# A change to a kernel

A Trainium2 kernel in raw Bass. Each change is traced through the code before it is run; then its result is given, and at the end why.

## The inputs

From the reference program:

~~~python
D_MODEL = 1024
BATCH = 1
SEQ = 512
DEPTH = 2
HEAD_DIM = 64
A_HEADS = 8
A_KV_HEADS = 2
B_HEADS = 8
B_KV_HEADS = 2
IDX_HEADS = 8
IDX_DIM = 64
WINDOW = 128
BLOCK = 128
TOPK_MAX = 256
ROPE_THETA = 10000.0
D_FF = ((-(-8 * D_MODEL // 3)) + 255) // 256 * 256
ALPHA = (2.0 * DEPTH) ** 0.25
BETA = (8.0 * DEPTH) ** -0.25
A_Q = A_HEADS * HEAD_DIM
A_KV = A_KV_HEADS * HEAD_DIM
B_Q = B_HEADS * HEAD_DIM
B_KV = B_KV_HEADS * HEAD_DIM
I_Q = IDX_HEADS * IDX_DIM
I_K = IDX_DIM
I_W = IDX_HEADS
_PIECES = [A_Q, A_KV, A_KV, B_Q, B_KV, B_KV, I_Q, I_K]
SPLITS = [int(v) for v in np.cumsum(_PIECES)]
D_IN = SPLITS[-1] + I_W
kernel_name = "hybrid_swa_sink_dsa_deepnorm_adaln"
_drawn_inputs = setup_inputs
def setup_inputs(seed: int = 0) -> dict:
    key = jax.random.key(seed)
    ks = jax.random.split(key, 20)
    f32 = jnp.float32
    nrm = lambda k, shape, s: jax.random.normal(k, shape, f32) * s
    x = nrm(ks[0], (BATCH, SEQ, D_MODEL), 1.0)
    c = nrm(ks[1], (BATCH, D_MODEL), 1.0)
    offset = jax.random.randint(ks[2], (BATCH, 1), 0, 1024, dtype=jnp.int32)
    positions = offset + jnp.arange(SEQ, dtype=jnp.int32)[None, :]
    w_ada = nrm(ks[3], (DEPTH, D_MODEL, 6 * D_MODEL), 0.5 * D_MODEL ** -0.5)
    b_ada = nrm(ks[4], (DEPTH, 6 * D_MODEL), 0.01)
    col_scale = np.ones((D_IN,), np.float32)
    col_scale[SPLITS[1]:SPLITS[2]] = BETA
    col_scale[SPLITS[4]:SPLITS[5]] = BETA
    w_in = nrm(ks[5], (DEPTH, D_MODEL, D_IN), D_MODEL ** -0.5) * jnp.asarray(col_scale)
    attn_sinks = nrm(ks[6], (DEPTH, A_HEADS), 1.0)
    g_a = 1.0 + nrm(ks[7], (DEPTH, A_Q), 0.02)
    g_b = 1.0 + nrm(ks[8], (DEPTH, B_Q), 0.02)
    w_o = nrm(ks[9], (DEPTH, A_Q + B_Q, D_MODEL), BETA * (A_Q + B_Q) ** -0.5)
    ln1_g = 1.0 + nrm(ks[10], (DEPTH, D_MODEL), 0.02)
    ln1_b = nrm(ks[11], (DEPTH, D_MODEL), 0.02)
    w_gate = nrm(ks[12], (DEPTH, D_MODEL, D_FF), D_MODEL ** -0.5)
    w_up = nrm(ks[13], (DEPTH, D_MODEL, D_FF), D_MODEL ** -0.5)
    w_down = nrm(ks[14], (DEPTH, D_FF, D_MODEL), BETA * D_FF ** -0.5)
    ln2_g = 1.0 + nrm(ks[15], (DEPTH, D_MODEL), 0.02)
    ln2_b = nrm(ks[16], (DEPTH, D_MODEL), 0.02)
    return {"x": x, "c": c, "positions": positions, "w_ada": w_ada, "b_ada": b_ada,
            "w_in": w_in, "attn_sinks": attn_sinks, "g_a": g_a, "g_b": g_b, "w_o": w_o,
            "ln1_g": ln1_g, "ln1_b": ln1_b, "w_gate": w_gate, "w_up": w_up, "w_down": w_down,
            "ln2_g": ln2_g, "ln2_b": ln2_b}
def setup_inputs(seed=0):
    import zlib
    import numpy as np
    out = dict(_drawn_inputs(seed))
    spreads = {}
    factors = {'attn_sinks': 4.013, 'g_a': 6.032, 'g_b': 5.72}
    for name, (base, spread) in spreads.items():
        noise = np.random.default_rng([zlib.crc32(name.encode()), seed]).standard_normal(out[name].shape)
        drawn = base * np.exp(spread * noise) if base else spread * noise
        out[name] = __import__('jax').numpy.asarray(drawn.astype(out[name].dtype))
    for name, factor in factors.items():
        out[name] = (out[name] * factor).astype(out[name].dtype)
    return out
~~~

## The kernel

This version passes the check below. Parts that the changes do not touch are left out, as marked.

~~~python
from collections import namedtuple
from contextlib import ExitStack
import numpy as np
import concourse.bass as bass
from concourse import mybir
F32 = mybir.dt.float32
F32R = mybir.dt.float32r
I32 = mybir.dt.int32
ALU = mybir.AluOpType
ACT = mybir.ActivationFunctionType
P = 128
D_MODEL, SEQ, DEPTH = 1024, 512, 2
HD = 64
HEADS = 8
KV_HEADS = 2
PAIRS = HEADS // KV_HEADS
TOPK = min(256, SEQ // 4)
D_FF = ((-(-8 * D_MODEL // 3)) + 255) // 256 * 256
ALPHA = (2.0 * DEPTH) ** 0.25
LN_EPS, RMS_EPS = 1e-5, 1e-6
ROPE_THETA = 10000.0
T = SEQ // P
KD = D_MODEL // P
HALF = D_MODEL // 2
FC = D_FF // P
FG = (12, FC - 12)
PW = 1024
CW = (512, 328, 512, 256, 512)
CK = (2, 2, 2, 4, 2)
CP = tuple(KD // k for k in CK)
C0P = tuple(sum(CP[:c]) for c in range(5))
WO_P = sum(CP)
GU_P = (WO_P + 8, WO_P + 8 + 2 * FG[0] + FG[0])
DN_P = (GU_P[0] + 2 * FG[0], GU_P[1] + 2 * FG[1])
NP = DN_P[1] + FG[1]
RING = 4
assert NP % RING == 0 and NP == 92 and D_MODEL == 1024 and SEQ == 512
PHASES = [(C0P[c], CP[c]) for c in range(5)] + [(WO_P, 4), (WO_P + 4, 4)]
for _g in range(2):
    PHASES += [(DN_P[_g], FG[_g] // 2), (DN_P[_g] + FG[_g] // 2, FG[_g] // 2)]
WO0, WO1, DN00, DN01, DN10, DN11 = range(5, 11)
BANKS = {0: 0, 1: 4, 2: 0, 3: 0, WO0: 0, WO1: 4, DN00: 0, DN01: 4, DN10: 4, DN11: 0}
GU_BANK = (4, 0)
Run = namedtuple("Run", "l g f0 n")
RUNS = (Run(0, 1, 0, FG[1]), Run(1, 0, 4, FG[0] - 4), Run(1, 1, 0, FG[1]))
UNIT_ROWS = HALF
COLS = SEQ // 2
A_BANK, C_BANK, E_BANK, GU_TEMP = (0, 1), (5, 2), (4, 3), (6, 7)
T3_BANKS = (2, 3)
def own_units(n):
    units = [("G1", 0), ("X", 0)]
    for f in range(n):
        units += [("S4", f - 1)] if f > 0 else []
        units += [("X", f + 1)] if f + 1 < n else []
# ... lines 55 to 61 stand in the diff
SC_W = 1152
P_RING = 4
QB_BANK = 5
QB_FREE = 40
REDUCE_AT = 36
PAIRS_FROM = 48
PT_RING = 4
DVE_HEADS = (3, 7)
LAG_T, LAG_V = 3, 5
LAG_NORM, LAG_ROOT, LAG_SCALE, LAG_Y, LAG_SPLIT = 6, 7, 8, 11, 12
QB_FRONT = 3
QB_STEPS = (None,) * QB_FRONT + (1,) + tuple(4 + 5 * n // 2 for n in range((T - 1) * CP[4]))
ROPE_AT = tuple(QB_STEPS[CP[4] * t + CP[4] - 1] + 2 for t in range(T))
QB_AT = (9, 21, 30, 45)
ASIDE = range(2 * KD + 4, 3 * KD)
WO_AT = (42, 47, 52, 57)
GATE_AT = 63
GAIN_AT = (39, 44, 49, 54, 58, 60, 62, 64)
AFFINE_AT = (4, 8, 18, 28)
EARLY_ROUNDS = 2
INDEX_ROUNDS = 3
ROUNDS_AT = {1: [5 * n // 2 for n in range(TOPK // 8 - EARLY_ROUNDS)],
             2: [8, 12, 16, 19, 24, 26, 29] + [39, 41, 43, 46, 48, 50, 52],
             3: [1 + 13 * n // 4 for n in range(TOPK // 8 - EARLY_ROUNDS - INDEX_ROUNDS)]}
ROUND_TILES = {i: [t for t in IDX_TILES if i in ROUNDS_AT[t]] for i in range(64)}
MASKS_AT = {36: (1,), 41: (3,), 54: (2,)}
SH1, SC1, SH2, SC2, GT1, GT2 = range(6)
ADA_ORDER = ((0, SH1), (0, SC1), (0, SH2), (0, GT1), (0, SC2), (1, SH1), (1, SC1), (1, SH2), (1, SC2),
             (0, GT2), (1, GT1), (1, GT2))
ADA_COLUMNS = 8
SUM_FIRST = ((1, 3, 5, 7), (8, 9, 10))
VECTOR_FIRST = ((0, 2, 4, 6), (11, 12, 13, 14, 15))
MOD_WIDE = (P, 64)
TAKEN = -3.3e38
CUT = -3.1e38
NEG = -1.0e38
def keys_of(unit):
    kind, t = unit
    lo = max(t - 1, 0) * P if kind == "A" else 0
    return lo, (t + 1) * P
def build_trunk(nc, x, x_t, c_col, positions, inv_freq, weights, w_ada, b_ada, b_gate, ln_col, ln_row, sinks, g_col, out):
    with ExitStack() as ctx:
        def sb(name, shape, dt=F32, on=ctx):
            return on.enter_context(nc.sbuf_tensor(name, shape, dt))
        def sem(name):
            return ctx.enter_context(nc.semaphore(name))
        bank = [ctx.enter_context(nc.psum_tensor(f"bank{i}", [P, 512], F32)) for i in range(8)]
        w_raw = sb("w_raw", [P, RING, PW])
        w_hi = sb("w_hi", [P, RING, PW], F32R)
        w_lo = sb("w_lo", [P, RING, PW], F32R)
        xs = sb("xs", [P, T, D_MODEL])
        with ExitStack() as behind:
            hT_hi_raw = sb("hT_hi_raw", [P, KD, SEQ], on=behind)
            hT_lo_raw = sb("hT_lo_raw", [P, KD, SEQ], on=behind)
            t4_lo = sb("t4_lo", [P, KD // 2, COLS], F32R, on=behind)
            sb("ada_slots", [P, RING - 2, PW], on=behind)
            t1_lo_slot = sb("t1_lo_slot", [P, KD // 2, COLS], F32R, on=behind)
            t4_hi = sb("t4_hi", [P, KD // 2, COLS], F32R, on=behind)
            t1_hi_acc = sb("t1_hi_acc", [P, KD // 2, COLS], F32R, on=behind)
            t2_hi = sb("t2_hi", [P, KD // 2, COLS], F32R, on=behind)
            sb("gate_row", [P, PW], on=behind)
            t1_hi_row = sb("t1_hi_row", [P, KD // 2, COLS], F32R, on=behind)
            t1_lo_row = sb("t1_lo_row", [P, KD // 2, COLS], F32R, on=behind)
        hT_hi = sb("hT_hi", [P, KD, SEQ], F32R)
        hT_lo = sb("hT_lo", [P, KD, SEQ], F32R)
        scratch = sb("scratch", [P, PW])
        ada_w = sb("ada_w", [P, RING, PW])
        ada_acc = sb("ada_acc", [P, 2, PW])
        gt_row = sb("gt_row", [P, D_MODEL])
        g_row = sb("g_row", [P, D_MODEL])
        b_row = sb("b_row", [P, D_MODEL])
        ident = sb("ident", [P, P])
        ones = sb("ones", [P, P])
        band = sb("band", [P, 2 * P])
        cos_t = sb("cos_t", [P, T, HD])
        sin_t = sb("sin_t", [P, T, HD])
        cc = sb("cc", [P, 2, KD])
        modb = sb("modb", [P, 6 * DEPTH, KD])
        mod = sb("mod", [P, 6 * DEPTH, KD])
        mod_sum = sb("mod_sum", [P, KD])
# ... lines 142 to 254 left out
        sink_diff = sem("sink_diff")
        sink_exp = sem("sink_exp")
# ... lines 257 to 282 left out
        mod_summed = sem("mod_summed")
        mod_reduced = sem("mod_reduced")
        gate_in = [sem("gate_in0"), sem("gate_in1")]
        gt_spread = sem("gt_spread")
        gt_taken = sem("gt_taken")
        dve_step = sem("dve_step")
        rope_angle = sem("rope_angle")
        rope_table = sem("rope_table")
        t_raw = sem("t_raw")
        t_step = sem("t_step")
        t_hi_ready = sem("t_hi_ready")
        t_lo_ready = sem("t_lo_ready")
        weights_summed = sem("weights_summed")
        unit_hi = sem("unit_hi")
        unit_lo = sem("unit_lo")
        p1_done = sem("p1_done")
        p2_done = sem("p2_done")
        p3_done = sem("p3_done")
        p4_done = sem("p4_done")
        p5_done = sem("p5_done")
        p6_done = sem("p6_done")
        p7_done = sem("p7_done")
        c_seeded = sem("c_seeded")
        p16_taken = sem("p16_taken")
        p167_taken = sem("p167_taken")
        x_summed = sem("x_summed")
        gate2_summed = sem("gate2_summed")
        up2_summed = sem("up2_summed")
        silu1_done = sem("silu1_done")
        gu1_ready = sem("gu1_ready")
        def mod_column(g, k, n):
            b, at = (2 + k // 4, (k % 4) * P) if g == 0 else (6, k * 64)
            return bank[b][:, at:at + n]
        def ring_place(n):
            return n if n < ASIDE[0] else n - len(ASIDE)
        def ring_lap(n):
            return (ring_place(n) - 2 * KD) // RING + 1
        def columns_to(g):
            return sum(v not in (GT1, GT2) for _, v in ADA_ORDER[:g + 1])
        def acc_of(g):
            return g % 2 if g < 5 else int(g not in (9, 11))
        def converted(l, p):
            return l * NP + p + 1
        def used(l, p):
            return RING + l * NP + p + 1
        def gained(p):
            l, j = p // NP, (p % NP - WO_P) % 4
            return [(slice(kk * 512, (kk + 1) * 512), gcol[:, l, j // 2, (2 * j + kk) % 4:(2 * j + kk) % 4 + 1])
                    for kk in range(2)]
        def slot(l, p):
            return (l * NP + p) % RING
        def place(q, t):
            return WO0_ORDER.index(t) if q == WO0 else t
        def wait_phase(eng, l, q, t):
            if place(q, t) < T - 1:
                eng.wait_ge(tile_done, l * 33 + 3 * q + place(q, t) + 1)
            else:
                eng.wait_ge(piece_used, used(l, PHASES[q][0] + PHASES[q][1] - 1))
        def dve_chunks(stage, t):
            return 0 if stage > 0 and t < 2 else 4
        def scaled_dve(stage, t):
            return t + 1 if stage == 0 else T + 2 * (stage - 1) + max(t - 1, 0)
        def x_columns(stage, t, b0, k):
            if stage == 0:
                return xs[:, t, k * P:(k + 1) * P]
            return bank[b0 + 2 * (t % 2) + k // 4][:, (k % 4) * P:(k % 4 + 1) * P]
        def h_part(stage, t):
            return gt_row if stage == 0 and t % 2 else scratch
        def parts_free(eng, stage, t):
            back = 2 if stage == 0 else 1
            if stage > 0 or t >= back:
                eng.wait_ge(h_hi, at_tile(stage, t) - back)
                eng.wait_ge(h_lo, at_tile(stage, t) - back)
        def at_tile(stage, t):
            return T * stage + t + 1
        def at_chunk(l, c, t):
            return 20 * l + 4 * c + t + 1
        def at_evac(l, c, t):
            return at_chunk(l, c, t) - T
        def at_roped(l, c, t):
# ... lines 363 to 368 stand in the diff
            return 24 * l + 4 * (q - WO0) + t + 1
        def rs_index(l, r):
            return 16 * l + r
        def qk_bank(c, t):
            return {0: 4 + t, 2: (4, 6, 7, 4)[t], 4: 2}[c]
        def index_bank(h):
            return bank[4 + (h + 2) % 4]
        def run_of(l, g):
            return next((r for r in RUNS if (r.l, r.g) == (l, g)), None)
        def earlier(r):
            return RUNS[:RUNS.index(r)]
        def at_f(r, f):
            return sum(e.n for e in earlier(r)) + f + 1
        def at_p3(r, f):
            return sum(e.n - 1 for e in earlier(r)) + f + 1
        def at_own(r, kind, f):
            return sum(len(own_units(e.n)) for e in earlier(r)) + own_units(r.n).index((kind, f)) + 1
        def at_sum(r, kind, f):
            return sum(2 * e.n for e in earlier(r)) + 2 * f + SUMS.index(kind) + 1
        def gate_piece(r, f):
            return GU_P[r.g] + 2 * (r.f0 + f)
        def up_piece(r, f):
            return gate_piece(r, f) + 1
        def done_before(r):
            return gu_before(r.l, r.g) + r.f0
        def place7(r, kind, f):
            last = f == r.n - 1
            at = {"G1": (0, (f + 1) % 2), "U2": (3, 1) if last else (0, (f + 1) % 2), "S2": (1, 0), "G2": (1, 1),
                  "S3": (2, 0), "S1": (2, 1), "S4": (1, 0) if last else (3, 0)}[kind]
            return (at[0] + slot(r.l, gate_piece(r, 0))) % RING, at[1]
        def unit_in(w, r, kind, f):
            s, half = place7(r, kind, f)
            return w[:, s, half * HALF:(half + 1) * HALF]
        def both_in(w, r, kind, f):
            return w[:, place7(r, kind, f)[0], :]
        def y_views(r, f, w):
            halves = w_raw[:].rearrange("p s (two n) -> p (s two) n", two=2)
            g1, u2 = 2 * slot(r.l, gate_piece(r, f)), 2 * slot(r.l, up_piece(r, f - 1)) + 1
            first = "G1" if g1 < u2 else "U2"
            src = halves[:, min(g1, u2):max(g1, u2) + 1:abs(u2 - g1), :]
            assert place7(r, first, f if first == "G1" else f - 1)[1] == 0
            return src, both_in(w, r, "G1", f).rearrange("p (two n) -> p two n", two=2)
        def raw_ready(eng, l, p):
            eng.wait_ge(raw_in[slot(l, p)], 16 * ((l * NP + p) // RING + 1))
        def gu_before(l, g):
            return l * FC + g * FG[0]
        def s_bank(n):
            return bank[3 + n % 2] if n < QB_FREE else bank[(QB_BANK, 3, 4)[(n - QB_FREE) % 3]]
        def on_dve(u, h):
            return u >= 6 and h in DVE_HEADS
        dve_heads = 2 * len(DVE_HEADS)
        def wait_pT(eng, l, u, h):
            flat = [(a, b) for a in range(8) for b in range(HEADS) if (a, b) <= (u, h)]
            n_dve = sum(on_dve(a, b) for a, b in flat)
            if on_dve(u, h):
                eng.wait_ge(pT_dve, l * dve_heads + n_dve)
            else:
                eng.wait_ge(pT_act, l * (64 - dve_heads) + len(flat) - n_dve)
        def back(u, h, n):
            i = 8 * u + h - n
            return None if i < 0 else (i // 8, i % 8)
        def rope_views(c, t):
            heads = (8, 4, 8, 2, 8)[c]
            v = pk[:, t, 0:heads * HD] if c in (1, 3) else pq[:, (c // 2) % 2, t, :]
            parts = scratch if c % 2 == 0 else gt_row
            return heads, [a.rearrange("p (h d) -> p h d", h=heads)
                           for a in (v, parts[:, 0:heads * HD], parts[:, 512:512 + heads * HD])]
        def rotate(engine, c, t, src=None):
            heads, (v, a, b) = rope_views(c, t)
            if src is not None:
                v = src[:].rearrange("p (h d) -> p h d", h=heads)
            def over_heads(table):
                return table[:, t, :].unsqueeze(1).to_broadcast([P, heads, HD])
            halves = [x.rearrange("p h (two n) -> p h two n", two=2) for x in (v, b, over_heads(sin_t))]
            engine.tensor_tensor(halves[1], halves[0][:, :, ::-1, :], halves[2], ALU.mult)
            return engine.tensor_tensor(a, v, over_heads(cos_t), ALU.mult)
        def rotate_sum(engine, c, t):
            _, (v, a, b) = rope_views(c, t)
            return engine.tensor_tensor(v, a, b, ALU.add)
        block = ctx.enter_context(nc.Block())
        @block.sync
        def _(sp):
# ... lines 451 to 475 left out
        def _(pool):
# ... lines 477 to 658 left out
        def _(pe):
# ... lines 660 to 912 left out
            def pair_scores(l, u, h):
                t = UNITS[u][1]
# ... lines 915 to 922 left out
            def head_scores(l, u, h):
                kind, t = UNITS[u]
                lo, hi = keys_of(UNITS[u])
# ... lines 926 to 935 left out
                if kind == "B" and h == 0:
# ... lines 937 to 939 left out
                a = int(kind == "A")
                pe.matmul(s_bank(n)[:, 0:hi - lo], qT[:, a, h // 2, t * P:(t + 1) * P],
                          kT[:, a, h % 2, lo:hi], start=True, stop=True).then_inc(scored, 1)
            def transpose_p(l, u, h):
                lo, hi = keys_of(UNITS[u])
# ... lines 945 to 952 left out
            def head_values(l, u, h):
                kind, t = UNITS[u]
                lo, hi = keys_of(UNITS[u])
# ... lines 956 to 961 left out
                v = v_a if kind == "A" else v_b
# ... lines 963 to 992 left out
            def out_first(l, t):
                p0, n = PHASES[WO0]
                pe.wait_ge(yT_lo, at_unit(l, UNITS.index(("B", t))))
# ... lines 996 to 1318 left out
        def _(act):
# ... lines 1320 to 1332 left out
                act.wait_ge(x_transposed, at_tile(stage, t))
                if stage == 0:
                    act.wait_ge(x_in[t], 16)
                parts_free(act, stage, t)
                if t == 0 and stage % 2 == 1:
                    act.wait_ge(yT_lo, at_unit(stage // 2, 7))
                    act.wait_ge(gt_taken, 2 * (stage // 2) + 1)
                elif t == 0 and stage > 0:
                    act.wait_ge(gt_taken, stage)
                for k in range(dve_chunks(stage, t), KD):
                    m = nc.scalar.activation(h_part(stage, t)[:, k * P:(k + 1) * P],
                                             x_columns(stage, t, b0, k), ACT.Identity, scale=hcoef[:, stage, 0, k:k + 1],
                                             bias=hcoef[:, stage, 1, k:k + 1])
                m.then_inc(h_scaled_act, 1)
                convert(stage // 2, upto)
                act.wait_ge(h_scaled_act, at_tile(stage, t))
                act.wait_ge(h_scaled_dve, scaled_dve(stage, t))
                nc.scalar.activation(hT_hi[:, :, t * P:(t + 1) * P],
                                     h_part(stage, t)[:].rearrange("p (k s) -> p k s", k=KD), ACT.Copy)\
                    .then_inc(h_hi, 1)
            def evacuate(l, c, t):
                wait_phase(act, l, c, t)
                src = bank[QB_BANK if c == 4 else BANKS[c] + t]
                if c in (0, 2, 4):
                    if l == 0 and c == 2:
                        act.wait_ge(aside_summed, 3)
                    if l > 0 and c == 0:
                        act.wait_ge(qk_transposed, at_chunk(l - 1, 4, t))
                    elif l > 0 and c == 2:
                        act.wait_ge(p_transposed, 64 * l)
                    nc.scalar.activation(pq[:, (c // 2) % 2, t, :], src[:], ACT.Copy).then_inc(proj_evac, 1)
                elif c == 1:
                    if l > 0:
                        act.wait_ge(qk_transposed, at_chunk(l - 1, 3, t))
                    for d in range(2):
                        nc.scalar.activation(pk[:, t, d * HD:(d + 1) * HD], src[:, 0:HD], ACT.Copy)
                    nc.scalar.activation(pk[:, t, P:2 * P], src[:, HD:HD + P], ACT.Copy)
                    nc.scalar.activation(v_b[:, t, 0:P], src[:, HD + P:HD + 2 * P], ACT.Copy)
                    nc.scalar.activation(v_b[:, t, P:P + HD], src[:, HD + P:2 * HD + P], ACT.Copy)
                    nc.scalar.activation(wi[:, t, :], src[:, HD + 2 * P:HD + 2 * P + HEADS], ACT.Copy,
                                         scale=HEADS ** -0.5 * HD ** -0.5).then_inc(proj_evac, 1)
                else:
                    act.wait_ge(qk_transposed, at_chunk(l, 1, t))
                    nc.scalar.activation(pk[:, t, 0:P], src[:, 0:P], ACT.Copy)
                    nc.scalar.activation(v_a[:, t, 0:P], src[:, P:2 * P], ACT.Copy)
                    nc.scalar.activation(v_a[:, t, P:P + HD], src[:, P:P + HD], ACT.Copy).then_inc(proj_evac, 1)
            def scale_aside(i):
                act.wait_ge(aside_in[i], 16)
                nc.scalar.activation(aside[i], aside[i], ACT.Copy, scale=cc[:, 1, 4 + i:5 + i]).then_inc(aside_scaled, 1)
            def copy_q(l, c, t):
                act.wait_ge(qk_transposed, at_chunk(l, c, t))
                if c == 4 and t == 0:
                    act.wait_ge(idx_scored, 24 * (l + 1))
                nc.scalar.activation(qT[:, (c // 2) % 2, :, t * P:(t + 1) * P],
                                     bank[qk_bank(c, t)][:].rearrange("p (j s) -> p j s", j=4), ACT.Copy)\
                    .then_inc(qk_ready, 1)
            def copy_keys(l, c):
                act.wait_ge(qk_transposed, at_chunk(l, c, T - 1))
                if c == 1:
                    nc.scalar.activation(kiT[:], bank[4][:], ACT.Copy).then_inc(qk_ready, 1)
                for g in range(KV_HEADS):
                    half = slice(g * HD, (g + 1) * HD)
                    nc.scalar.activation(kT[half, c // 2, g, :], bank[5 if c == 1 else 0][half, :], ACT.Copy)\
                        .then_inc(qk_ready, 1 if (c, g) == (1, 0) else 2)
            def relu(l, i, h):
                act.wait_ge(idx_scored, 24 * l + 8 * i + h + 1)
                part = index_bank(h)[:, 0:(IDX_TILES[i] + 1) * P]
                nc.scalar.activation(part, part, ACT.Relu).then_inc(relu_done, 1)
            def exponential(l, u, h):
                lo, hi = keys_of(UNITS[u])
                n = 8 * u + h
                act.wait_ge(masked, at_head(l, u, h))
                p = prob[:, n % P_RING, 0:hi - lo]
                nc.scalar.activation(p, p, ACT.Exp, scale=-1.0, bias=nmax[:, u % 2, h:h + 1],
                                     accum_out=rowsum[:, u % 2, h:h + 1]).then_inc(probs, 1)
            def copy_p(l, u, h):
                lo, hi = keys_of(UNITS[u])
                act.wait_ge(p_transposed, at_head(l, u, h))
                if before := back(u, h, PT_RING):
                    act.wait_ge(av_done, at_head(l, *before))
# ... lines 1413 to 1419 stand in the diff
                nc.scalar.activation(bank[u % 2][:], y[:, u % 2, :], ACT.Square, scale=512 ** -0.5,
                                     accum_out=mean_sq[:, u % 2, :]).then_inc(y_squared, 1)
            def scale_y(l, u):
                n = rs_index(l, u)
                act.wait_ge(rs_done, n + 1)
                act.wait_ge(y_squared, at_unit(l, u))
                nc.scalar.activation(y[:, u % 2, :], y[:, u % 2, :], ACT.Copy, scale=rs_out[:, n:n + 1])\
                    .then_inc(y_ready, 1)
            def split_y(l, u):
                kind, t = UNITS[u]
                act.wait_ge(y_transposed, at_unit(l, u))
                k0 = 0 if kind == "A" else 4
                nc.scalar.activation(hT_hi[:, k0:k0 + 4, t * P:(t + 1) * P],
                                     bank[2][:].rearrange("p (k s) -> p k s", k=4), ACT.Copy).then_inc(yT_hi, 1)
            def attention(l):
                for i in range(64 + LAG_SPLIT):
                    if 0 <= i - LAG_T < 64:
                        u, h = (i - LAG_T) // 8, (i - LAG_T) % 8
                        if not on_dve(u, h):
                            copy_p(l, u, h)
                    if i < 64:
                        exponential(l, i // 8, i % 8)
                        u, h = i // 8, i % 8
                        if h == 7 and UNITS[u][0] == "A":
                            sink_weight(l, u)
                    if i - 1 in QB_STEPS[CP[4] - 1::CP[4]]:
                        evacuate(l, 4, QB_STEPS.index(i - 1) // CP[4])
                    for lag, part in ((LAG_NORM, square_y), (LAG_SCALE, scale_y), (LAG_SPLIT, split_y)):
                        if (i - lag) % 8 == 7 and i > lag:
                            part(l, (i - lag) // 8)
                    if i in QB_AT:
                        copy_q(l, 4, QB_AT.index(i))
                    if i in WO_AT:
                        convert(l, WO_P + WO_AT.index(i) + 1)
            def feed(l, g):
                p0 = GU_P[g]
                f0 = gu_before(l, g)
                s0 = slot(l, p0)
                with act.Fori(0, FG[g] // 2) as i:
                    for f in range(2):
                        act.wait_ge(piece_used, i * 4 + used(l, p0 + 2 * f))
                        nc.scalar.activation(silu_g[:, f, :], bank[GU_BANK[g] + 2 * f][:], ACT.Silu)\
                            .then_inc(gate_read, 1)
                        for j in (2 * f + 4, 2 * f + 5):
                            s = (s0 + j) % RING
                            act.wait_ge(raw_in[s], i * 16 + 16 * ((l * NP + p0 + j) // RING + 1))
                            act.wait_ge(piece_used, i * 4 + (l * NP + p0 + j + 1))
                            nc.scalar.activation(w_hi[:, s, :], w_raw[:, s, :], ACT.Copy).then_inc(hi_ready, 1)
                        act.wait_ge(gu_ready, i * 2 + (f0 + f + 1 + 2))
                        nc.scalar.activation(gu_hi[:, bass.ds(i * 2 + f, 1), :], gu[:, f:f + 1, :], ACT.Copy)\
                            .then_inc(gu_hi_ready, 1)
                conv[0] += 4 * (FG[g] // 2)
            def split_input(l, n):
                act.wait_ge(t_raw, 4 * l + T_ORDER.index(n) + 1)
                if n == 3 and l > 0:
                    act.wait_ge(piece_used, used(l, gate_piece(run_of(l, 0), 0) - 1))
                    for half in range(2):
                        m = nc.scalar.activation(t3_part(hT_hi, half), t3_raw(half), ACT.Copy)
                    m.then_inc(t_hi_ready, 1)
                    return
                if n == 0 and l > 0:
                    act.wait_ge(gt_spread, 2 * l + 2)
                hi, raw = ((t1_hi[l][:], t1_b[l]), (t2_hi[:], t2_b), (t4_hi[:], t4_b),
                           (hT_hi[(slice(None),) + b12], hT_lo_raw[(slice(None),) + b12]))[n]
                nc.scalar.activation(hi, raw, ACT.Copy).then_inc(t_hi_ready, 1)
            def feed_seven(r):
                def entry(f, s):
                    if f == 0:
                        act.wait_ge(piece_used, used(r.l, gate_piece(r, 0) - RING + s))
                def first_unit():
                    raw_ready(act, r.l, gate_piece(r, 0))
                    entry(0, 0)
                    nc.scalar.activation(unit_in(w_hi, r, "G1", 0), w_raw[:, slot(r.l, gate_piece(r, 0)), 0:HALF], ACT.Copy)\
                        .then_inc(unit_hi, 1)
                def y_unit(f):
                    raw_ready(act, r.l, up_piece(r, f - 1))
                    raw_ready(act, r.l, gate_piece(r, f))
                    act.wait_ge(p1_done, at_f(r, f - 1))
                    if f >= 2:
                        act.wait_ge(p4_done, at_f(r, f - 2))
# ... lines 1500 to 1716 left out
        def _(dve):
# ... lines 1718 to 1831 left out
                    dve.wait_ge(h_lo, at_tile(0, T - 1))
                else:
                    dve.wait_ge(roped, at_roped(0, 0, t) - 1)
                rotate(nc.vector, 0, t, bank[BANKS[0] + t]).then_inc(rotated, 1)
                dve.wait_ge(rotated, at_roped(0, 0, t))
                rotate_sum(nc.vector, 0, t).then_inc(roped, 1)
            def add_index_head(l, i, h):
                t = IDX_TILES[i]
                w = (t + 1) * P
                n = 24 * l + 8 * i + h
                dve.wait_ge(relu_done, n + 1)
                part = index_bank(h)[:, 0:w]
                sc = scores[:, SC_AT[t]:SC_AT[t] + w]
                weight = wi[:, t, h:h + 1]
                if h == 0:
                    nc.vector.tensor_scalar(sc, part, weight, None, ALU.mult).then_inc(idx_acc, 1)
                else:
                    nc.vector.scalar_tensor_tensor(out=sc, in0=part, scalar=weight, in1=sc, op0=ALU.mult, op1=ALU.add)\
                        .then_inc(idx_acc, 1)
                dve.wait_ge(idx_acc, n + 1)
                if h == HEADS - 1:
                    own = scores[:, SC_AT[t] + t * P:SC_AT[t] + w]
                    step(nc.vector.tensor_tensor(own, own, band[:, P:2 * P], ALU.add))
                    top_step[t] = steps[0]
            def top_max(t):
                sc = scores[:, SC_AT[t]:SC_AT[t] + (t + 1) * P]
                dve.wait_ge(dve_step, top_step[t])
                nc.vector.max(top8[:, t, :], sc).then_inc(dve_step, 1)
                steps[0] += 1
                top_step[t] = steps[0]
            def top_replace(t):
                sc = scores[:, SC_AT[t]:SC_AT[t] + (t + 1) * P]
                dve.wait_ge(dve_step, top_step[t])
                nc.vector.match_replace(out=sc, in_to_replace=top8[:, t, :], in_values=sc, imm_value=TAKEN)\
                    .then_inc(dve_step, 1)
                steps[0] += 1
                top_step[t] = steps[0]
            def top_rounds(r0, r1):
                for r in range(r0, r1):
                    for t in IDX_TILES:
                        top_max(t)
                    for t in IDX_TILES:
                        top_replace(t)
            def top_mask(t):
                sc = scores[:, SC_AT[t]:SC_AT[t] + (t + 1) * P]
                dve.wait_ge(dve_step, top_step[t])
                step(nc.vector.tensor_scalar(sc, sc, CUT, NEG, ALU.is_gt, ALU.mult))
            def mask_scores(l, u, h):
                kind, t = UNITS[u]
                lo, hi = keys_of(UNITS[u])
                n = 8 * u + h
                dve.wait_ge(scored, at_head(l, u, h))
                if n >= P_RING:
                    dve.wait_ge(p_transposed, at_head(l, u, h) - P_RING)
                else:
                    dve.wait_ge(qk_transposed, at_chunk(l, 2, T - 1))
                if h == 0 and u >= 2:
                    dve.wait_ge(probs, at_head(l, u - 2, 7))
                if kind == "A":
                    mask = band[:] if t > 0 else band[:, P:2 * P]
                    start = nsink[:, l, h:h + 1]
                else:
                    mask = scores[:, SC_AT[t]:SC_AT[t] + hi - lo] if t > 0 else band[:, P:2 * P]
                    start = 3.0e38
                nc.vector.tensor_tensor_reduce(out=prob[:, n % P_RING, 0:hi - lo], in0=s_bank(n)[:, 0:hi - lo],
                                               in1=mask, scale=-(HD ** -0.5), scalar=start, op0=ALU.add,
                                               op1=ALU.min, accum_out=nmax[:, u % 2, h:h + 1]).then_inc(masked, 1)
            def copy_p(l, u, h):
                lo, hi = keys_of(UNITS[u])
                dve.wait_ge(p_transposed, at_head(l, u, h))
                if before := back(u, h, PT_RING):
                    dve.wait_ge(av_done, at_head(l, *before))
                nc.vector.tensor_copy(pT[:, h % PT_RING, 0:hi - lo], bank[6 + h % 2][:, 0:hi - lo]).then_inc(pT_dve, 1)
            def sink_difference(l, u):
                dve.wait_ge(masked, at_head(l, u, 7))
                nc.vector.tensor_tensor(es[:, u % 2, :], nmax[:, u % 2, :], nsink[:, l, :], ALU.subtract)\
                    .then_inc(sink_diff, 1)
            def norm_y(l, u):
                kind, t = UNITS[u]
                b = u % 2
# ... lines 1912 to 1918 stand in the diff
                dve.wait_ge(av_done, at_head(l, u, 7))
                if u >= 2:
                    dve.wait_ge(y_transposed, at_unit(l, u - 2))
                nc.vector.tensor_tensor(y[:, b, :].rearrange("p (h d) -> p h d", h=HEADS),
                                        bank[b][:].rearrange("p (h d) -> p h d", h=HEADS),
                                        recip[:, b, :].unsqueeze(2).to_broadcast([P, HEADS, HD]), ALU.mult)\
                    .then_inc(y_normed, 1)
            def ask_root(l, u):
                n = rs_index(l, u)
                dve.wait_ge(y_squared, at_unit(l, u))
                nc.vector.tensor_scalar(rs_in[:, n:n + 1], mean_sq[:, u % 2, :], RMS_EPS, None, ALU.add)\
                    .then_inc(rs_asked, 1)
            def split_y(l, u):
                kind, t = UNITS[u]
                k0 = 0 if kind == "A" else 4
                dve.wait_ge(yT_hi, at_unit(l, u))
                cols = slice(t * P, (t + 1) * P)
                nc.vector.tensor_tensor(hT_lo[:, k0:k0 + 4, cols], bank[2][:].rearrange("p (k s) -> p k s", k=4),
                                        hT_hi[:, k0:k0 + 4, cols].bitcast(F32), ALU.subtract).then_inc(yT_lo, 1)
            def residual(l, q, t, first):
                half = (q - WO0) % 2
                cols = slice(half * HALF, (half + 1) * HALF)
                wait_phase(dve, l, q, t)
                if q == WO0 and l > 0:
                    dve.wait_ge(affine_done, at_tile(2 * l - 1, t))
                elif q == WO0:
                    dve.wait_ge(x_rows_in[t], 16)
                nc.vector.tensor_tensor(ztmp[:], bank[BANKS[q] + t][:], gt_row[:, cols], ALU.mult)\
                    .then_inc(z_done, 1)
                dve.wait_ge(z_done, at_z(l, q, place(q, t)))
                step(nc.vector.scalar_tensor_tensor(out=xs[:, t, cols], in0=xs[:, t, cols],
                                                    scalar=ALPHA if first else 1.0, in1=ztmp[:],
                                                    op0=ALU.mult, op1=ALU.add))
                if q in (WO0, WO1, DN10, DN11):
                    steps[0] += 1
                    nc.vector.bn_stats(stats[:, t, half, :], xs[:, t, cols]).then_inc(dve_step, 1)
            def moments(l, second, t):
                r = rs_index(l, 8 + 4 * second + t)
                dve.wait_ge(dve_step, steps[0])
                step(nc.vector.bn_aggr(mean_var[:, t, :], stats[:, t, :, :]))
                nc.vector.tensor_scalar(rs_in[:, r:r + 1], mean_var[:, t, 1:2], LN_EPS, None, ALU.add)\
                    .then_inc(rs_asked, 1)
            def normalise(l, second, t):
                r = rs_index(l, 8 + 4 * second + t)
                dve.wait_ge(rs_done, r + 1)
                nc.vector.tensor_scalar(xs[:, t, :], xs[:, t, :], mean_var[:, t, 0:1], rs_out[:, r:r + 1],
                                        ALU.subtract, ALU.mult).then_inc(xhat_ready, 1)
            def output_tile(t):
                r = rs_index(DEPTH - 1, 12 + t)
                dve.wait_ge(row_in, 32 * 2 * DEPTH)
                for half in range(2):
                    cols = slice(half * HALF, (half + 1) * HALF)
                    m = nc.vector.scalar_tensor_tensor(out=xs[:, t, cols], in0=xs[:, t, cols],
                                                       scalar=mean_var[:, t, 0:1], in1=g_row[:, cols],
                                                       op0=ALU.subtract, op1=ALU.mult)
                    if t == T - 1 and half == 0:
                        dve.wait_ge(last_root, 1)
                        nc.vector.reciprocal(rs_out[:, r:r + 1], rs_out[:, r:r + 1]).then_inc(rs_done, 1)
                step(m)
                dve.wait_ge(rs_done, r + 1)
                for half in range(2):
                    cols = slice(half * HALF, (half + 1) * HALF)
                    nc.vector.scalar_tensor_tensor(out=xs[:, t, cols], in0=xs[:, t, cols],
                                                   scalar=rs_out[:, r:r + 1], in1=b_row[:, cols],
                                                   op0=ALU.mult, op1=ALU.add).then_inc(out_ready, 1)
            def last_tiles(l, q, b0):
                second = int(q == DN11)
                stage = 2 * l + 1 + second
                pieces = (l, GU_P[0]) if q == WO1 else (l + 1, 0)
                def convert_next(n):
                    convert(pieces[0], pieces[1] + n)
                for t in range(T):
                    residual(l, q, t, not second)
                    moments(l, second, t)
                    if t == T - 1:
                        convert_next(2)
                    normalise(l, second, t)
                    if 0 < t < T - 1:
                        split_h(stage, t - 1)
                    if t == T - 2:
# ... lines 1999 to 2054 left out
            def attention(l):
                for i in range(64 + LAG_SPLIT):
# ... lines 2057 to 2060 left out
                    if i < 64:
                        u, h = i // 8, i % 8
                        mask_scores(l, u, h)
                        if h == 7 and UNITS[u][0] == "A":
# ... lines 2065 to 2501 left out
    before = np.concatenate([np.stack([one, zero])[None], rows[:-1]])
# ... lines 2503 to 2527 left out
~~~

## The check

Each version is built for the chip and then run in the instruction-level simulator with its race detector on. The run must end, and the outputs must be finite and agree with the reference within bounds. A version can fail by a data race, a semaphore race, a deadlock, NaN or inf, wrong values, a read of memory that it has not written, or a refusal by the build. The simulator fills memory that was never written with NaN and refuses most reads of bytes that still belong to an earlier tile. The race detector takes semaphore waits and drains, with what follows from them, as order. Queue order serves between TensorE's matmuls and transposes, except in the row-tile case below; on another engine it does not order a compute instruction's write after an earlier compute instruction's read, whatever the distance. It also counts as data races, when nothing orders them, two engines on one PSUM bank and 32-partition quadrant, reads included; two matmuls from different row tiles of one tiling mode into one bank and quadrant; and two Pool instructions in which different Q7 cores both read or both write the same 16 partitions, the cores being counted from each operand's start partition. A wait on an engine's compute instruction covers its earlier compute instructions. Most reads of SBUF or PSUM bytes last written under another tensor's name are refused, padding included.

## Change 1, to the kernel above

~~~diff
--- before.py
+++ after.py
@@ -55,7 +55,7 @@
     return units + [("S4", n - 1)]
 T_ORDER = (0, 1, 2, 3)
 SUMS = ("S2", "S4")
-UNITS = [("A", t) for t in range(T)] + [("B", 0), ("B", 1), ("B", 3), ("B", 2)]
+UNITS = [("A", 0), ("A", 1), ("B", 0), ("A", 2), ("A", 3), ("B", 1), ("B", 3), ("B", 2)]
 IDX_TILES = (3, 2, 1)
 WO0_ORDER = (0, 3, 1, 2)
 SC_AT = (None, 0, 256, 640)
@@ -363,6 +363,8 @@
             return (12 * l if c % 2 == 0 else 8 * l) + 4 * (c // 2) + t + 1
         def at_head(l, u, h):
             return 64 * l + 8 * u + h + 1
+        def nth_a(u):
+            return sum(kind == "A" for kind, _ in UNITS[:u + 1])
         def at_unit(l, u):
             return 8 * l + u + 1
         def at_z(l, q, t):
@@ -1413,7 +1415,7 @@
                 nc.scalar.activation(pT[:, h % PT_RING, 0:hi - lo], bank[6 + h % 2][:, 0:hi - lo], ACT.Copy)\
                     .then_inc(pT_act, 1)
             def sink_weight(l, u):
-                act.wait_ge(sink_diff, 4 * l + u + 1)
+                act.wait_ge(sink_diff, 4 * l + nth_a(u))
                 nc.scalar.activation(es[:, u % 2, :], es[:, u % 2, :], ACT.Exp).then_inc(sink_exp, 1)
             def square_y(l, u):
                 act.wait_ge(y_normed, at_unit(l, u))
@@ -1912,7 +1914,7 @@
                 dve.wait_ge(probs, at_head(l, u, 7))
                 total = rowsum[:, b, :]
                 if kind == "A":
-                    dve.wait_ge(sink_exp, 4 * l + u + 1)
+                    dve.wait_ge(sink_exp, 4 * l + nth_a(u))
                     step(nc.vector.tensor_tensor(es[:, b, :], rowsum[:, b, :], es[:, b, :], ALU.add))
                     total = es[:, b, :]
                 step(nc.vector.reciprocal(recip[:, b, :], total))
~~~

### Trace

1. Hunks in order.
   - `UNITS` becomes A0, A1, B0, A2, A3, B1, B3, B2. B0 moves from u=4 to u=2, A2 from 2 to 3, A3 from 3 to 4. Slots u=5, 6, 7 keep B1, B3, B2.
   - `nth_a(u)` counts the A units up to u.
   - ACT `sink_weight` waits `sink_diff` at `4*l + nth_a(u)`.
   - DVE `norm_y` waits `sink_exp` at the same value.

   Buffers keyed by u include `es`, `nmax`, `rowsum`, `y` and banks 0/1. Those keyed by tile include `qT`, `kT`, `scores` and `hT`.

2. Sink counts. `nth_a` for u = 0, 1, 3, 4 is 1, 2, 3, 4. In layer 1 the waits are 5, 6, 7, 8. `sink_difference` signals once per A unit, in u order, on one engine. The old `u + 1` would have asked 5 at u=4 in layer 0, where only four increments exist. The fourth increment is A3's own, so `4*l + nth_a(u)` matches.

3. `es[:, u % 2, :]` now serves u=0, 4 in half 0 and u=1, 3 in half 1. `sink_difference(1)` runs near i=15 and `sink_difference(3)` near i=31. `norm_y(1)` runs near i=21, where it waits `sink_exp` and reads `es` in instructions passed to `step`, before `y_normed`. DVE `norm_y(2)` at i=29 waits `y_transposed` for unit 0 only. Does a wait cover `norm_y(1)`'s read of half 1? ACT `square_y(1)` waits `y_normed` at i=22. The later `probs`, waited by `mask_scores` at u=3 (it needs `probs` of u=1) and heads after it, and `masked(3,7)`, waited by `sink_difference`, carry that: `p_transposed` waits at n=31 cover probabilities up to n=27, issued on ACT after `square_y(1)`. The reuse is ordered, and half 0 has 32 heads between uses.

4. `nmax` of u is read by `sink_difference(u)` and rewritten at u+2. `norm_y(u)` at i=8u+13 waits `sink_exp(u)`, which follows `sink_diff(u)`, before `mask_scores(u+2,0)` at 8u+16. For a B unit there is no sink read, and `dve.wait_ge(probs, at_head(l, u - 2, 7))` covers ACT's reads.

5. Are B0's queries ready at n=16? `QB_STEPS` is None, None, None, 1, then 4, 6, 9, 11, 14, 16, 19, 21, 24, 26, 29, 31. Tile 0 is projected by i=1 and `ROPE_AT[0]` is 3. `QB_AT` is (9, 21, 30, 45), so `copy_q(l, 4, 0)` is issued at i=9. B0's first score is n=16, seven heads later. Scores before n=40 alternate banks 3 and 4, so PE has little room to run ahead. B1 at n=40 and B3 at n=48 still follow copies at 21 and 45. The guard under `if kind == "B" and h == 0:` is left out; the old order, with B1 at n=40 before tile 3's copy at 45, shows it cannot require all four copies.

6. Masks. B0 has t=0 and takes `band[:, P:2 * P]`, written with no top-k dependence. `MASKS_AT` finishes tile 1 at 36, tile 3 at 41 and tile 2 at 54, ahead of n=40, 48, 56 as before.

7. `hT` overwriting. B0's `split_y` moves to i=16+7+12=35 and writes k 4..7 of tile 0, whose chunk-4 projection ended at i=1. A2's split is at 43 (tile 2 ended at 21), A3's at 51 (tile 3 ended at 31). `y_transposed` comes from PE, which issued those projection matmuls earlier, so the writes are covered.

8. `out_first` waits `yT_lo` only for the B unit. A t precedes B t for every tile: 0<2, 1<5, 3<7, 4<6. `yT_lo` at the B unit therefore includes the A half. For t=0 the value falls from 5 to 3. Could that expose bank 0, used by unit 6? Even value 5 did not cover unit 6, so bank protection cannot come from this line; the rest of the function is left out.

9. Widths. u=2 has 128 keys, u=3 and u=4 have 256. `keys_of` feeds scores, `prob`, transposes and `pT` alike. `on_dve` still starts at u=6 and `wait_pT` counts by (u,h). Bank 2's y transposes keep their u-based times; bank 5 becomes a score bank at n=40, after tile 3's evacuation at i=32. `bank[u % 2]` alternation does not depend on kind.

10. Weighing. All visible counts and tile-keyed accesses hold under the new order. The riskiest new access is B0's read of `qT[:, 0]` for tile 0 at n=16, met by the copy at i=9 under the B-unit guard, whose body is left out. The next is `es` reuse, closed by the chain in step 3. The forecast is a pass.

Verdict before the run: it passes the check (chance of passing: 82 in 100).

### Result

The version passed the check. It also gave the right result on a Trainium2 chip.

## Why change 1 passed

A near version deadlocked:

~~~text
DeadlockException: Deadlock detected!
simulate(): machine quiescent with 18 timeline(s) still parked — deadlock:
  Core 0: DVE waits for PE, PE waits for ACT, ACT waits for DVE.
  The program has branches, so an instruction said to be still to come may never run.
  Core 0: DVE is stuck at I-12424 (EventSemaphore, just before kernel.py:1896): scored (Sem166) is 35 and must be >= 36. PE I-1923 (Matmult, kernel.py:941) would add 1, but comes 9 instructions after I-1911, where PE is stuck; 92 more instructions would add to it.
[cut]
~~~

From that version to this one:

~~~diff
--- before.py
+++ after.py
@@ -364,4 +364,6 @@
         def at_head(l, u, h):
             return 64 * l + 8 * u + h + 1
+        def nth_a(u):
+            return sum(kind == "A" for kind, _ in UNITS[:u + 1])
         def at_unit(l, u):
             return 8 * l + u + 1
@@ -1414,5 +1416,5 @@
                     .then_inc(pT_act, 1)
             def sink_weight(l, u):
-                act.wait_ge(sink_diff, 4 * l + u + 1)
+                act.wait_ge(sink_diff, 4 * l + nth_a(u))
                 nc.scalar.activation(es[:, u % 2, :], es[:, u % 2, :], ACT.Exp).then_inc(sink_exp, 1)
             def square_y(l, u):
@@ -1913,5 +1915,5 @@
                 total = rowsum[:, b, :]
                 if kind == "A":
-                    dve.wait_ge(sink_exp, 4 * l + u + 1)
+                    dve.wait_ge(sink_exp, 4 * l + nth_a(u))
                     step(nc.vector.tensor_tensor(es[:, b, :], rowsum[:, b, :], es[:, b, :], ALU.add))
                     total = es[:, b, :]
~~~

The place most easily broken is the sink handshake. The code's rule is that `sink_difference` adds one to `sink_diff` per A unit, so the count follows A units, not slots. The new `UNITS` puts B0 at u=2, so A2 at u=3 is the third A unit and A3 at u=4 the fourth. `act.wait_ge(sink_diff, 4 * l + nth_a(u))` asks 3 and 4 for them, and `norm_y` asks the same of `sink_exp`.

The near version kept `4 * l + u + 1`. In layer 0 at u=3 ACT asked for 4 when only A0, A1 and A2 had signalled. The fourth increment belongs to A3 and comes after `masked` of head (4,7), n=39. The message shows DVE needing `scored` 36, which is head n=35, still inside A3. PE was waiting for ACT and ACT for DVE. That ACT was parked in `sink_weight` at u=3 is likely, as the message's printed part does not name its instruction.

In the old order the A units were u=0 to 3, so `u + 1` equalled the A count. B0's early start is also served: `copy_q` for tile 0 is issued at i=9, before n=16.

The trace in hindsight. The forecast was right. Step 2 decided it by counting one `sink_diff` increment per A unit. It illustrated the old expression with u=4 asking 5, which is true, but the run stops earlier: u=3 asks 4 with three increments given.

Step 3 is false in "`square_y(1)` waits `y_normed` at i=22": with `LAG_NORM` 6 and head n=15 it is issued at i=21. The `probs` wait of `mask_scores` at u=3, which step 3 also names, carries nothing here: it covers up to n=15, issued on ACT at i=15, before `square_y(1)`. The chain stands through the `p_transposed` wait, since the exponential of n=27 comes later on ACT.

Step 5's guard and step 8's bank protection rested on left-out lines, as did the `norm_y` times in steps 3 and 4. The pass settles both doubts for the check.

To carry over. When a unit order is changed so that units of one kind are no longer a prefix, recount every semaphore that only that kind increments. Compare each wait value with the increments issued before that wait can be met, not only with the final total.
